# A change to a kernel

A Trainium2 kernel in Tile. Each change is traced through the code before it is run; then its result is given, and at the end why.

## The inputs

From the reference program:

~~~python
D_MODEL = 1024
BATCH = 1
SEQ = 1024
DEPTH = 2
HEAD_DIM = 64
D_ATTN = D_MODEL // 2
ATTN_HEADS = D_ATTN // HEAD_DIM
Q_BLOCK = 128
D_CONV = D_MODEL // 4
CONV_K = 3
D_POOL = D_MODEL // 4
POOL_WINDOWS = (2, 4, 8, 16)
POOL_GROUPS = len(POOL_WINDOWS)
POOL_GROUP_DIM = D_POOL // POOL_GROUPS
POOL_OUT_DIM = D_MODEL // POOL_GROUPS
N_BRANCHES = 3
D_FF = -(-8 * D_MODEL // (3 * 256)) * 256
EPS = 1e-6
IN_SIZES = (D_ATTN, D_ATTN, D_ATTN, ATTN_HEADS, D_CONV, D_CONV, D_CONV, D_POOL, N_BRANCHES * D_MODEL)
D_IN = sum(IN_SIZES)
IN_SPLITS = tuple(int(v) for v in np.cumsum(IN_SIZES)[:-1])
kernel_name = "fox_conv_pool_gated_hybrid"
_drawn_inputs = setup_inputs
def setup_inputs(seed: int = 0) -> dict:
    key = jax.random.key(seed)
    ks = jax.random.split(key, 16)
    nrm = lambda k, shape, fan_in: jax.random.normal(k, shape, jnp.float32) * (fan_in ** -0.5)
    return {
        "x": jax.random.normal(ks[0], (BATCH, SEQ, D_MODEL), jnp.float32),
        "norm_mix_g": 1.0 + 0.02 * jax.random.normal(ks[1], (DEPTH, D_MODEL), jnp.float32),
        "w_in": nrm(ks[2], (DEPTH, D_MODEL, D_IN), D_MODEL),
        "forget_b": jax.random.uniform(ks[3], (DEPTH, ATTN_HEADS), jnp.float32, 2.0, 5.0),
        "q_norm_g": 1.0 + 0.02 * jax.random.normal(ks[4], (DEPTH, HEAD_DIM), jnp.float32),
        "k_norm_g": 1.0 + 0.02 * jax.random.normal(ks[5], (DEPTH, HEAD_DIM), jnp.float32),
        "w_attn_out": nrm(ks[6], (DEPTH, D_ATTN, D_MODEL), D_ATTN),
        "conv_w": nrm(ks[7], (DEPTH, CONV_K, D_CONV), CONV_K),
        "w_conv_out": nrm(ks[8], (DEPTH, D_CONV, D_MODEL), D_CONV),
        "pool_w": nrm(ks[9], (DEPTH, POOL_GROUPS, POOL_GROUP_DIM, POOL_OUT_DIM), POOL_GROUP_DIM),
        "pool_scale": 1.0 + 0.1 * jax.random.normal(ks[10], (DEPTH, D_MODEL), jnp.float32),
        "w_o": nrm(ks[11], (DEPTH, D_MODEL, D_MODEL), D_MODEL),
        "norm_ffn_g": 1.0 + 0.02 * jax.random.normal(ks[12], (DEPTH, D_MODEL), jnp.float32),
        "w_ffn_in": nrm(ks[13], (DEPTH, D_MODEL, 2 * D_FF), D_MODEL),
        "w_ffn_out": nrm(ks[14], (DEPTH, D_FF, D_MODEL), D_FF),
    }
def setup_inputs(seed=0):
    import zlib
    import numpy as np
    out = dict(_drawn_inputs(seed))
    spreads = {}
    factors = {'q_norm_g': 8.0, 'k_norm_g': 8.0, 'norm_ffn_g': 3.173}
    for name, (base, spread) in spreads.items():
        noise = np.random.default_rng([zlib.crc32(name.encode()), seed]).standard_normal(out[name].shape)
        drawn = base * np.exp(spread * noise) if base else spread * noise
        out[name] = __import__('jax').numpy.asarray(drawn.astype(out[name].dtype))
    for name, factor in factors.items():
        out[name] = (out[name] * factor).astype(out[name].dtype)
    return out
~~~

## The kernel

This version passes the check below. Parts that the changes do not touch are left out, as marked.

~~~python
from collections import deque
from contextlib import ExitStack
import concourse.bass as bass
import concourse.tile as tile
from concourse import mybir
from concourse._compat import with_exitstack
from concourse.masks import make_identity
F32 = mybir.dt.float32
F32R = mybir.dt.float32r
AF = mybir.ActivationFunctionType
ALU = mybir.AluOpType
PSUM = bass.MemoryType.PSUM
DRAM = bass.MemoryType.DRAM
P = 128
S = 1024
D = 1024
KT = D // P
NH = 2
HN = S // NH
L = 2
HEADS = 8
HD = 64
PAIRS = HEADS // 2
DIN = 5640
OFF_Q, OFF_K, OFF_V, OFF_F = 0, 512, 1024, 1536
OFF_CX, OFF_CB, OFF_CC, OFF_PX, OFF_G = 1544, 1800, 2056, 2312, 2568
DFF = 2816
FB = DFF // P
EPS = 1e-6
NEG = -1.0e30
GROUPS = [(0, 2), (2, 4), (6, 4), (10, 4), (14, 4), (18, 4)]
LOOK = 2
FINE = 4
GATES = (2, 3, 3, 3, 4)
class Unit:
    def __init__(self, specs, run, fine=1):
        self.specs = specs
        self.fine = fine
        self.run = run
@with_exitstack
def trunk_kernel(ctx: ExitStack, tc: tile.TileContext, x, norm_mix_g, w_in, forget_b, q_norm_g, k_norm_g,
                 w_attn_out, conv_w, w_conv_out, pool_w, pool_scale, w_o, norm_ffn_g, w_ffn_in, w_ffn_out, out):
    nc = tc.nc
    V, A, G, T = nc.vector, nc.scalar, nc.gpsimd, nc.tensor
    const = ctx.enter_context(tc.tile_pool(name="const", bufs=1))
    dr = ctx.enter_context(tc.tile_pool(name="dr", bufs=1, space=DRAM))
    ps = ctx.enter_context(tc.tile_pool(name="ps", bufs=1, space=PSUM))
    idf = const.tile([P, P], F32, name="idf")
    make_identity(nc, idf)
    idr = const.tile([P, P], F32R, name="idr")
    V.tensor_copy(out=idr, in_=idf)
    cst = ExitStack()
    sp_ = cst.enter_context(tc.tile_pool(name="cst", bufs=1))
    stage = sp_.tile([P, P], F32, name="stage")
    maskr = const.tile([P, P], F32R, name="maskr")
    G.memset(stage, 0.0)
    G.affine_select(out=stage, in_=stage, pattern=[[-1, P]], compare_op=ALU.is_ge, fill=NEG, base=0,
                    channel_multiplier=1)
    V.tensor_copy(out=maskr, in_=stage)
    stage1 = sp_.tile([P, P], F32, name="stage1")
    G.memset(stage1, 1.0)
    ones = const.tile([P, P], F32R, name="ones")
    V.tensor_copy(out=ones, in_=stage1)
    stage2 = sp_.tile([P, P], F32, name="stage2")
# ... lines 65 to 67 left out
    bones = const.tile([P, P], F32R, name="bones")
    V.tensor_copy(out=bones, in_=stage2)
    eps8 = const.tile([P, 1], F32, name="eps8")
    G.memset(eps8, EPS * D / P)
    def columns(src, n, name):
        t = const.tile([P, L, n], F32, name=name)
        nc.sync.dma_start(out=t, in_=src.rearrange("l (k p) -> p l k", p=P))
        return t
    x_first = True
    gm = const.tile([P, L, KT], F32, name="gm")
    gf = const.tile([P, L, KT], F32, name="gf")
    psc = const.tile([P, L, KT], F32, name="psc")
    cw = const.tile([P, L, 3, 2], F32, name="cw")
    gq = const.tile([P, L], F32, name="gq")
    gk = const.tile([P, L], F32, name="gk")
    fb = const.tile([HEADS, L], F32, name="fb")
    G.dma_start(out=gm, in_=norm_mix_g.rearrange("l (k p) -> p l k", p=P))
    for e in range(2):
        G.dma_start(out=gq[e * HD:(e + 1) * HD, :], in_=q_norm_g.rearrange("l p -> p l"))
        G.dma_start(out=gk[e * HD:(e + 1) * HD, :], in_=k_norm_g.rearrange("l p -> p l"))
    G.dma_start(out=fb, in_=forget_b.rearrange("l p -> p l"))
    G.dma_start(out=gf, in_=norm_ffn_g.rearrange("l (k p) -> p l k", p=P))
    G.dma_start(out=psc, in_=pool_scale.rearrange("l (k p) -> p l k", p=P))
    for l in range(L):
        G.dma_start(out=cw[:, l], in_=conv_w[l].rearrange("j (c p) -> p j c", p=P))
    gqs = const.tile([P, L], F32, name="gqs")
    V.tensor_scalar(out=gqs, in0=gq, scalar1=HD ** -0.5, scalar2=None, op0=ALU.mult)
    rw = const.tile([P, 2], F32, name="rw")
    icnt = const.tile([P, 2, 16], F32, name="icnt")
    for g in range(4):
        w = 2 << g
        rows = slice((g % 2) * HD, (g % 2 + 1) * HD)
        G.memset(rw[rows, g // 2:g // 2 + 1], 1.0 / w)
        G.memset(icnt[rows, g // 2, :], 1.0 / w)
        for c in range(w - 1):
            G.memset(icnt[rows, g // 2, c:c + 1], 1.0 / (c + 1))
    cst.close()
    wp = ctx.enter_context(tc.tile_pool(name="wp", bufs=4))
    hp = ctx.enter_context(tc.tile_pool(name="hp", bufs=1))
    xs = {}
    def xspill(m, n, src):
        t = dr.tile([P, HN], F32, tag=f"xs{m}{n}", name=f"xs{m}{n}")
        G.dma_start(out=t, in_=src)
        xs[m, n] = t
    plan = deque()
    loaded = deque()
    def load(spec, pool=None, tag="w", size=1024):
        pool, bufs = (wp, 3) if pool is None else (pool, 1)
        src, shape = spec[0:2]
        copies = spec[2] if len(spec) > 2 else 1
        cnt = shape[0] * shape[1]
        raw = wp.tile([P, 1024], F32, tag="wr", name="wr", bufs=2)
        rv = raw[:, 0:cnt]
        step_ = P // copies
        for c in range(copies):
            nc.sync.dma_start(out=rv[c * step_:(c + 1) * step_].rearrange("p (a b) -> p a b", b=shape[-1]), in_=src)
        hi = pool.tile([P, size], F32R, tag=tag + "h", name=tag + "h", bufs=bufs)
        lo = pool.tile([P, size], F32R, tag=tag + "l", name=tag + "l", bufs=bufs)
        A.copy(out=hi[:, 0:cnt], in_=rv)
        V.tensor_tensor(out=lo[:, 0:cnt], in0=rv, in1=hi[:, 0:cnt].bitcast(F32), op=ALU.subtract)
        view = lambda t: t[:, 0:cnt].rearrange("p (a b) -> p a b", b=shape[-1])
        return view(hi), view(lo)
    def load_f(spec):
        src, shape = spec
        raw = wp.tile([P, 1024], F32, tag="wr", name="wr", bufs=2)
        rv = raw[:, 0:KT * HEADS].rearrange("p (a b) -> p a b", b=HEADS)
        nc.sync.dma_start(out=rv, in_=src)
        hi = wp.tile([P, 1024], F32R, tag="wh", name="wh", bufs=3)
        hv = hi.rearrange("p (a b) -> p a b", b=P)
        V.memset(hi.bitcast(F32), 0.0)
        V.tensor_copy(out=hv[:, :, 0:HEADS], in_=rv)
        V.tensor_tensor(out=hv[:, :, 32:32 + HEADS], in0=rv, in1=hv[:, :, 0:HEADS].bitcast(F32), op=ALU.subtract)
        return hv, None
    def prefetch():
        pending = sum(len(u.specs) for u in plan if u in loaded_w)
        for u in plan:
            if u in loaded_w:
                continue
            if pending and pending + len(u.specs) > LOOK:
                break
            loaded_w[u] = [load_f(s) if s[1] == "f" else load(s) for s in u.specs]
            pending += len(u.specs)
    loaded_w = {}
    current = [None]
    def step():
        while True:
            if current[0] is None:
                if not plan:
                    return False
                u = plan[0]
                if u not in loaded_w:
                    prefetch()
                w = loaded_w.pop(u)
                plan.popleft()
                prefetch()
                current[0] = u.run(w)
            try:
                next(current[0])
                run_later()
                return True
            except StopIteration:
                current[0] = None
    later = []
    def defer(fn, steps=3):
        later.append([steps, fn])
    def run_later(all_=False):
        for e in list(later):
            e[0] -= 1
            if e[0] <= 0 or all_:
                later.remove(e)
                e[1]()
    def drain():
        while step():
            pass
        while later:
            run_later(True)
    def wspec(src, rows, c0, cols):
        return (src[rows[0]:rows[1], c0:c0 + cols].rearrange("(k p) m -> p k m", p=P), ((rows[1] - rows[0]) // P, cols))
    wide_tags = ["d0", "d1", "d2", "pv", "qk", "pt", "qk", "pt"]
    dense_tags = [wide_tags]
    dense_at = [0]
    def dbank():
        tags = dense_tags[0]
        t = tags[dense_at[0] % len(tags)]
        dense_at[0] += 1
        return ps.tile([P, HN], F32, tag=t, name="dps", bufs=2 if t in ("qk", "pt") else 1)
    def mm3(dst, ws, rs, start=True, stop=True):
        n = len(ws)
        for k in range(n):
            (wh, wl), (rh, rl) = ws[k], rs[k]
            T.matmul(dst, lhsT=wh, rhs=rh, start=start and k == 0, stop=False)
            T.matmul(dst, lhsT=wh, rhs=rl, start=False, stop=False)
            T.matmul(dst, lhsT=wl, rhs=rh, start=False, stop=stop and k == n - 1)
    def hilo(hi, lo, src, eng=None):
        A.copy(out=hi, in_=src)
        V.tensor_tensor(out=lo, in0=src, in1=hi.bitcast(F32), op=ALU.subtract)
    def rsqrt_rep(pool, psum, inv_n, ytag, ttag):
        y = pool.tile([P, HN], F32, tag=ytag, name="ry")
        t = pool.tile([P, HN], F32, tag=ttag, name="rt")
        A.activation(out=y, in_=psum, func=AF.Ln, scale=inv_n)
        A.activation(out=y, in_=y, func=AF.Exp, scale=-0.5)
        A.activation(out=t, in_=y, func=AF.Square)
        V.scalar_tensor_tensor(out=t, in0=psum, scalar=-0.5 * inv_n, in1=t, op0=ALU.mult, op1=ALU.mult)
        V.scalar_tensor_tensor(out=y, in0=t, scalar=1.5, in1=y, op0=ALU.add, op1=ALU.mult)
        return y
    h = {}
    acc = {}
    def square_acc(pool, m, n, src):
        if m == 0:
            acc[n] = pool.tile([P, HN], F32, tag=f"acc{n}", name=f"acc{n}")
            A.activation(out=acc[n], in_=src, func=AF.Square)
        else:
            t = pool.tile([P, HN], F32, tag="sq", name="sq", bufs=2)
            A.activation(out=t, in_=src, func=AF.Square)
            V.tensor_tensor(out=acc[n], in0=acc[n], in1=t, op=ALU.add)
    def norm(pool, n, xt, g, spill):
        sh = pool.tile([P, HN], F32R, tag="sh", name="sh")
        sl = pool.tile([P, HN], F32R, tag="sl", name="sl")
        A.activation(out=sh, in_=acc[n], func=AF.Identity, bias=eps8[:, 0:1])
        V.scalar_tensor_tensor(out=sl, in0=acc[n], scalar=eps8[:, 0:1], in1=sh.bitcast(F32), op0=ALU.add,
                               op1=ALU.subtract)
        pss = dbank()
        T.matmul(pss, lhsT=ones, rhs=sh, start=True, stop=False)
        T.matmul(pss, lhsT=ones, rhs=sl, start=False, stop=True)
        r = rsqrt_rep(pool, pss, 1.0 / D, "ny", "nt")
        for k in range(KT):
            hf = pool.tile([P, HN], F32, tag="hf", name="hf", bufs=2)
            V.scalar_tensor_tensor(out=hf, in0=xt[k, n], scalar=g[:, k:k + 1], in1=r, op0=ALU.mult, op1=ALU.mult)
            hh = hp.tile([P, HN], F32R, tag=f"hh{k}{n}", name=f"hh{k}{n}")
            hl = hp.tile([P, HN], F32R, tag=f"hl{k}{n}", name=f"hl{k}{n}")
            hilo(hh, hl, hf)
            h[k, n] = (hh, hl)
            if spill:
                xspill(k, n, xt[k, n])
    def rhs_h(n):
        return [h[k, n] for k in range(KT)]
    def proj_unit(spec, evac, order=None):
        def run(w):
            wh, wl = w[0]
            for n in range(NH):
                b = dbank()
                rh = rhs_h(n)
                kf = KT // FINE
                for f in range(FINE):
                    mm3(b, [(wh[:, k, :], wl[:, k, :]) for k in range(f * kf, (f + 1) * kf)], rh[f * kf:(f + 1) * kf],
                        start=f == 0, stop=f == FINE - 1)
                    if f < FINE - 1:
                        yield
                evac(n, b)
                yield
        return Unit([spec], run, FINE)
    def merged_units(units):
        def run(w):
            gens, at = [], 0
            for u in units:
                gens.append(u.run(w[at:at + len(u.specs)]))
                at += len(u.specs)
            for n in range(NH):
                for u, g in zip(units, gens):
                    for _ in range(u.fine):
                        next(g)
                        yield
        return Unit([s for u in units for s in u.specs], run)
    stack = ExitStack()
    xp = stack.enter_context(tc.tile_pool(name="xp", bufs=1))
    def xtile(m, n):
        return xp.tile([P, HN], F32, tag=f"x{m}{n}", name=f"x{m}{n}")
    for n in range(NH):
        xin = [xp.tile([P, D], F32, tag="xin", name="xin", bufs=8) for i in range(4)]
        vs = xp.tile([P, 4], F32, tag="vs", name="vs", bufs=2)
        ys = xp.tile([P, 4], F32, tag="ys", name="ys", bufs=2)
        ts = xp.tile([P, 4], F32, tag="ts", name="ts", bufs=2)
        for i in range(4):
            nc.sync.dma_start(out=xin[i], in_=x[0, (n * 4 + i) * P:(n * 4 + i + 1) * P, :])
            junk = xp.tile([P, D], F32, tag="junk", name="junk", bufs=2)
            A.activation(out=junk, in_=xin[i], func=AF.Square, accum_out=vs[:, i:i + 1])
        V.tensor_scalar(out=vs, in0=vs, scalar1=1.0 / D, scalar2=EPS, op0=ALU.mult, op1=ALU.add)
        A.activation(out=ys, in_=vs, func=AF.Ln)
        A.activation(out=ys, in_=ys, func=AF.Exp, scale=-0.5)
        V.tensor_tensor(out=ts, in0=ys, in1=ys, op=ALU.mult)
        V.scalar_tensor_tensor(out=ts, in0=vs, scalar=-0.5, in1=ts, op0=ALU.mult, op1=ALU.mult)
        V.scalar_tensor_tensor(out=ys, in0=ts, scalar=1.5, in1=ys, op0=ALU.add, op1=ALU.mult)
        for i in range(4):
            V.tensor_scalar(out=xin[i], in0=xin[i], scalar1=ys[:, i:i + 1], scalar2=None, op0=ALU.mult)
        for m in range(KT):
            b = dbank()
            for i in range(4):
                T.transpose(b[:, i * P:(i + 1) * P], xin[i][:, m * P:(m + 1) * P], idf)
            hh = hp.tile([P, HN], F32R, tag=f"hh{m}{n}", name=f"hh{m}{n}")
            hl = hp.tile([P, HN], F32R, tag=f"hl{m}{n}", name=f"hl{m}{n}")
            g = gm[:, 0, m:m + 1]
            A.activation(out=hh, in_=b, func=AF.Identity, scale=g)
            V.scalar_tensor_tensor(out=hl, in0=b, scalar=g, in1=hh.bitcast(F32), op0=ALU.mult, op1=ALU.subtract)
            h[m, n] = (hh, hl)
    for l in range(L):
        stack.close()
        stack = ExitStack()
        ap = stack.enter_context(tc.tile_pool(name=f"ap{l}", bufs=1))
        dense_tags[0] = ["d0", "d1", "pv", "qk", "pt", "qk", "pt"]
        win = w_in[l]
        adr = {}
        tgate, spilled = {}, set()
        negc_dram = dr.tile([HEADS, S], F32, tag="negc", name="negc")
        sp = ap.tile([HEADS, S], F32, tag="lg", name="sp", bufs=3)
        def f_evac(n, b):
            cols = slice(n * HN, (n + 1) * HN)
            z = ap.tile([HEADS, HN], F32, tag="t0", name="z", bufs=2)
            e = ap.tile([HEADS, HN], F32, tag="t1", name="e")
            u = ap.tile([HEADS, HN], F32, tag="t2", name="u")
            ln = ap.tile([HEADS, HN], F32, tag="t3", name="ln")
            A.copy(out=z, in_=b[32:32 + HEADS, :])
            V.scalar_tensor_tensor(out=z, in0=b[0:HEADS, :], scalar=fb[:, l:l + 1], in1=z, op0=ALU.add, op1=ALU.add)
            V.scalar_tensor_tensor(out=e, in0=z, scalar=-1.0, in1=z, op0=ALU.mult, op1=ALU.min)
            A.activation(out=e, in_=e, func=AF.Exp)
            V.tensor_scalar(out=u, in0=e, scalar1=1.0, scalar2=None, op0=ALU.add)
            A.activation(out=ln, in_=u, func=AF.Ln)
            V.scalar_tensor_tensor(out=u, in0=u, scalar=-1.0, in1=e, op0=ALU.add, op1=ALU.subtract)
            V.tensor_tensor(out=ln, in0=ln, in1=u, op=ALU.subtract)
            V.tensor_scalar(out=z, in0=z, scalar1=-1.0, scalar2=0.0, op0=ALU.mult, op1=ALU.max)
            V.tensor_tensor(out=z, in0=z, in1=ln, op=ALU.add)
            V.tensor_tensor_scan(out=sp[:, cols], data0=z, data1=z,
                                 initial=0.0 if n == 0 else sp[:, n * HN - 1:n * HN], op0=ALU.add, op1=ALU.bypass)
            G.dma_start(out=negc_dram[:, cols], in_=sp[:, cols])
        def f_run(w):
            hv, _ = w[0]
            for n in range(NH):
                b = dbank()
                for k in range(KT):
                    T.matmul(b, lhsT=hv[:, k, :], rhs=h[k, n][0], start=k == 0, stop=False)
                    T.matmul(b, lhsT=hv[:, k, :], rhs=h[k, n][1], start=False, stop=k == KT - 1)
                f_evac(n, b)
                yield
        f_unit = Unit([(win[:, OFF_F:OFF_F + HEADS].rearrange("(k p) m -> p k m", p=P), "f")], f_run)
        heads = {}
        def pair_tiles(p):
            d = {}
            for nm in ("ka", "kb", "kl", "va", "vb"):
                d[nm] = ap.tile([P, S], F32R, tag=nm, name=f"{nm}{p}", bufs=2)
            heads[p] = d
        def qk_evac(p, which):
            def evac(n, b):
                if which == "q" and n == 0:
                    pair_tiles(p)
                qf = ap.tile([P, HN], F32, tag="t0", name="qf", bufs=2)
                A.copy(out=qf, in_=b)
                sq = ap.tile([P, HN], F32, tag="t1", name="qsq")
                A.activation(out=sq, in_=b, func=AF.Square)
                sh = ap.tile([P, HN], F32R, tag="t2", name="qsh")
                sl = ap.tile([P, HN], F32R, tag="t3", name="qsl")
                V.tensor_scalar(out=sh, in0=sq, scalar1=EPS, scalar2=None, op0=ALU.add)
                V.scalar_tensor_tensor(out=sl, in0=sq, scalar=EPS, in1=sh.bitcast(F32), op0=ALU.add, op1=ALU.subtract)
                defer(lambda: scale_qk(p, which, n, qf, sh, sl))
            return evac
        def scale_qk(p, which, n, qf, sh, sl):
            d = heads[p]
            cols = slice(n * HN, (n + 1) * HN)
            pss = ps.tile([P, HN], F32, tag="d2", name="pss")
            T.matmul(pss, lhsT=bones, rhs=sh, start=True, stop=False)
            T.matmul(pss, lhsT=bones, rhs=sl, start=False, stop=True)
            r = rsqrt_rep(ap, pss, 1.0 / HD, "t2", "t1")
            gcol = (gqs if which == "q" else gk)[:, l:l + 1]
            V.scalar_tensor_tensor(out=qf, in0=qf, scalar=gcol, in1=r, op0=ALU.mult, op1=ALU.mult)
            lo, hi = slice(0, HD), slice(HD, P)
            if which == "q":
                qa = ap.tile([P, HN], F32R, tag="qa", name="qa", bufs=3)
                qb = ap.tile([P, HN], F32R, tag="qb", name="qb", bufs=3)
                A.copy(out=qa[lo], in_=qf[lo])
                A.copy(out=qb[hi], in_=qf[hi])
                V.tensor_tensor(out=qa[hi], in0=qf[lo], in1=qa[lo].bitcast(F32), op=ALU.subtract)
                V.tensor_tensor(out=qb[lo], in0=qf[hi], in1=qb[hi].bitcast(F32), op=ALU.subtract)
                d["qa", n], d["qb", n] = qa, qb
            else:
                A.copy(out=d["ka"][lo, cols], in_=qf[lo])
                A.copy(out=d["kb"][hi, cols], in_=qf[hi])
                A.copy(out=d["ka"][hi, cols], in_=qf[lo])
                A.copy(out=d["kb"][lo, cols], in_=qf[hi])
                V.tensor_tensor(out=d["kl"][lo, cols], in0=qf[lo], in1=d["ka"][lo, cols].bitcast(F32),
                                op=ALU.subtract)
                V.tensor_tensor(out=d["kl"][hi, cols], in0=qf[hi], in1=d["kb"][hi, cols].bitcast(F32),
                                op=ALU.subtract)
        def v_evac(p):
            def evac(n, b):
                vf = ap.tile([P, HN], F32, tag="t0", name="vf", bufs=2)
                A.copy(out=vf, in_=b)
                defer(lambda: turn_v(p, n, vf), 2)
            return evac
        def turn_v(p, n, vf):
            d = heads[p]
            tb = ps.tile([P, HN], F32, tag="d2", name="vtp")
            for j in range(4):
                T.transpose(tb[:, j * P:(j + 1) * P], vf[:, j * P:(j + 1) * P], idf)
            tv = tb.rearrange("p (j e c) -> p j e c", j=4, e=2)
            for e, nm in enumerate(("va", "vb")):
                dv = d[nm].rearrange("p (j c) -> p j c", c=P)[:, n * 4:(n + 1) * 4, :]
                A.copy(out=dv[:, :, 0:HD], in_=tv[:, :, e, :])
                V.tensor_tensor(out=dv[:, :, HD:P], in0=tv[:, :, e, :], in1=dv[:, :, 0:HD].bitcast(F32),
                                op=ALU.subtract)
        def qkv_units(p):
            return [proj_unit(wspec(win, (0, D), OFF_Q + p * P, P), qk_evac(p, "q")),
                    proj_unit(wspec(win, (0, D), OFF_K + p * P, P), qk_evac(p, "k")),
                    proj_unit(wspec(win, (0, D), OFF_V + p * P, P), v_evac(p))]
        def gate_evac(br, m, pool, bufs, spill):
            def evac(n, b):
                t = pool().tile([P, HN], F32, tag="tg", name="tg", bufs=bufs)
                A.activation(out=t, in_=b, func=AF.Tanh, scale=0.5)
                if spill:
                    td = dr.tile([P, HN], F32, tag=f"td{br}{m}{n}", name="td")
                    G.dma_start(out=td, in_=t)
                    spilled.add((br, m, n))
                    t = td
                tgate[br, m, n] = t
            return evac
        def gate_unit(bm, pool=lambda: ap, bufs=1, spill=True):
            br, m = bm
            return proj_unit(wspec(win, (0, D), OFF_G + br * D + m * P, P), gate_evac(br, m, pool, bufs, spill))
# ... lines 423 to 425 left out
        def load_negc(p):
            for c in range(NH):
                for e in range(2):
                    hrow = negc_dram[2 * p + e:2 * p + e + 1, :]
                    t = ap.tile([P, HN], F32, tag="negcb", name="negcb", bufs=6)
                    nc.sync.dma_start(out=t, in_=hrow[:, c * HN:(c + 1) * HN].broadcast_to([P, HN]))
                    negc[p, e, c] = t
        def chunks(i):
            n_s = (i + 1) * P
            return [(c, c * HN, min(n_s, (c + 1) * HN)) for c in range(-(-n_s // HN))]
        def scores(ch):
# ... lines 437 to 442 left out
            lg = ap.tile([P, S], F32, tag="lg", name="lg", bufs=3)
            mx = ap.tile([P, 4], F32, tag="mx", name="mx", bufs=4)
            for c, c0, c1 in chunks(i):
                qk = ps.tile([P, HN], F32, tag="qk", name="qk", bufs=2)
# ... lines 447 to 462 left out
        def turn(ch, lg):
            p, i, e = ch
            res = []
            for c, c0, c1 in chunks(i):
                n = (c1 - c0) // P
                pt = ps.tile([P, HN], F32, tag="pt", name="pt", bufs=2)
                for j in range(n):
                    T.transpose(pt[:, j * P:(j + 1) * P], lg[:, c0 + j * P:c0 + (j + 1) * P], idf)
                pp = ap.tile([P, 4, 2, P], F32R, tag="pp", name="pp", bufs=3)
# ... lines 472 to 476 left out
        def values(ch, pps):
            p, i, e = ch
            vs = heads[p]["va" if e == 0 else "vb"]
            if e == 0:
                pvs[p, i] = ps.tile([P, 2, 2, P], F32, tag="pv", name="pv")
            pv = pvs[p, i]
            for c, c0, c1 in chunks(i):
                for j in range(c0 // P, c1 // P):
                    T.matmul(pv[:, e], lhsT=vs[:, j * P:(j + 1) * P], rhs=pps[c][:, j - c0 // P], start=j == 0, stop=j == i)
            if e == 0:
                return
            n = i // 4
            if i % 4 == 0:
                afs[p, n] = ap.tile([P, HN], F32, tag="af", name="af")
            af = afs[p, n]
            tmp = ap.tile([HD, 2, 2, P], F32, tag="tmpv", name="tmpv")
            A.copy(out=tmp, in_=pv[HD:P])
            V.tensor_tensor(out=tmp, in0=pv[0:HD], in1=tmp, op=ALU.add)
            for ee in range(2):
                V.tensor_tensor(out=af[ee * HD:(ee + 1) * HD, i % 4 * P:(i % 4 + 1) * P], in0=tmp[:, ee, 0],
                                in1=tmp[:, ee, 1], op=ALU.add)
            if i % 4 == 3:
                at = ap.tile([P, 2, HN], F32R, tag="at", name="at")
                hilo(at[:, 0, :], at[:, 1, :], af)
                adr[p, n] = dr.tile([P, 2, HN], F32R, tag=f"ad{p}{n}", name="ad")
                G.dma_start(out=adr[p, n], in_=at)
        gates = deque((br, m) for br in range(3) for m in range(KT))
        def some_gates(n, **kw):
            return [gate_unit(gates.popleft(), **kw) for _ in range(n)]
        u0 = qkv_units(0)
        first = merged_units([f_unit] + u0[0:2])
        if l == 0:
            plan.append(first)
        else:
            next_first.run = first.run
        plan.append(u0[2])
        plan.extend(some_gates(GATES[0]))
        drain()
        dense_tags[0] = ["d0", "d1"]
        chain = [(p, i, e) for p in range(PAIRS) for i in range(S // P) for e in range(2)]
        total = sum(3 * (i + 2) for i in range(S // P)) * 2
        lgs, pps = {}, {}
        quota = [0.0, 0]
        def fill(ch):
            quota[0] += per_pair * (ch[1] + 2) / total
            while quota[1] < round(quota[0]):
                step()
                quota[1] += 1
        per_pair = 0
        for k in range(len(chain) + 2):
            if k < len(chain):
                ch = chain[k]
                if ch[1] == 0 and ch[2] == 0:
# ... lines 530 to 532 left out
                    if p < PAIRS - 1:
                        q, k_, v = qkv_units(p + 1)
                        us = [q, us[0], k_, us[1], v] + us[2:]
                    plan.extend(us)
                    per_pair = FINE * NH * len(us)
                    quota[:] = [0.0, 0]
# ... lines 539 to 550 left out
        dense_tags[0] = wide_tags
        stack.close()
        stack = ExitStack()
        up_ = stack.enter_context(tc.tile_pool(name=f"up{l}", bufs=1))
        bp = stack.enter_context(tc.tile_pool(name=f"bp{l}", bufs=1))
        cstack = ExitStack()
        cp = cstack.enter_context(tc.tile_pool(name=f"cp{l}", bufs=1))
        a_rhs = {}
        for n in range(NH):
            for p in range(PAIRS):
                t = bp.tile([P, 2, HN], F32R, tag=f"a{p}{n}", name="art")
                G.dma_start(out=t, in_=adr[p, n])
                a_rhs[p, n] = (t[:, 0, :], t[:, 1, :])
        PADW = 16
        def wide(at, name):
            return cp.tile([P, PADW + S], F32, tag=f"c{at}", name=name)
        cu = {}
        cc_t, z_t, cv_t = {}, {}, {}
        def cc_evac(c):
            def evac(n, b):
                if n == 0:
                    cc_t[c] = wide(0, "cc")
                A.copy(out=cc_t[c][:, n * HN:(n + 1) * HN], in_=b)
            return evac
        def cx_evac(c):
            def evac(n, b):
                if n == 0:
                    z_t[c] = wide(1, "z")
                    cv_t[c] = wide(2, "cv")
                    V.memset(z_t[c][:, 0:2], 0.0)
                z, cv = z_t[c], cv_t[c][:, n * HN:(n + 1) * HN]
                o = n * HN
                V.tensor_tensor(out=z[:, 2 + o:2 + o + HN], in0=b, in1=cc_t[c][:, o:o + HN], op=ALU.mult)
                V.tensor_scalar(out=cv, in0=z[:, o:o + HN], scalar1=cw[:, l, 0, c:c + 1], scalar2=None, op0=ALU.mult)
                for j in (1, 2):
                    V.scalar_tensor_tensor(out=cv, in0=z[:, o + j:o + j + HN], scalar=cw[:, l, j, c:c + 1], in1=cv,
                                           op0=ALU.mult, op1=ALU.add)
            return evac
        def cb_evac(c):
            def evac(n, b):
                cv = cv_t[c][:, n * HN:(n + 1) * HN]
                V.tensor_tensor(out=cv, in0=b, in1=cv, op=ALU.mult)
                uh = up_.tile([P, HN], F32R, tag=f"cuh{c}{n}", name="cuh")
                ul = up_.tile([P, HN], F32R, tag=f"cul{c}{n}", name="cul")
                hilo(uh, ul, cv)
                cu[c, n] = (uh, ul)
            return evac
        px_t, pd = {}, {}
        def px_evac(c):
            def evac(n, b):
                if n == 0:
                    px_t[c] = wide(3, "px")
                    V.memset(px_t[c][:, 0:PADW], 0.0)
                A.copy(out=px_t[c][:, PADW + n * HN:PADW + (n + 1) * HN], in_=b)
                if n == 1:
                    sa = wide(4, "sa")
                    sb = wide(5, "sb")
                    V.memset(sa[:, 0:PADW], 0.0)
                    V.memset(sb[:, 0:PADW], 0.0)
                    px = px_t[c]
                    def shift_add(dst, src, sh, rows=slice(0, P)):
                        V.tensor_tensor(out=dst[rows, PADW:], in0=src[rows, PADW:], in1=src[rows, PADW - sh:-sh],
                                        op=ALU.add)
                    up = slice(HD, P)
                    shift_add(sa, px, 1)
                    if c == 0:
                        shift_add(sb, sa, 2, up)
                        res = ((slice(0, HD), sa), (up, sb))
                    else:
                        shift_add(sb, sa, 2)
                        shift_add(sa, sb, 4)
                        shift_add(sb, sa, 8, up)
                        res = ((slice(0, HD), sa), (up, sb))
                    for rows, s in res:
                        V.tensor_tensor(out=s[rows, PADW:PADW + 16], in0=s[rows, PADW:PADW + 16],
                                        in1=icnt[rows, c, :], op=ALU.mult)
                        V.tensor_tensor(out=s[rows, PADW:PADW + 16], in0=s[rows, PADW:PADW + 16],
                                        in1=px[rows, PADW:PADW + 16], op=ALU.subtract)
                        V.scalar_tensor_tensor(out=s[rows, PADW + 16:], in0=s[rows, PADW + 16:],
                                               scalar=rw[rows, c:c + 1], in1=px[rows, PADW + 16:], op0=ALU.mult,
                                               op1=ALU.subtract)
                    for nn in range(NH):
                        sc = slice(PADW + nn * HN, PADW + (nn + 1) * HN)
                        for e, (rows, s) in enumerate(res):
                            t = up_.tile([P, HN], F32R, tag=f"pd{2 * c + e}{nn}", name="pd")
                            orows = up if e == 0 else slice(0, HD)
                            A.copy(out=t[rows], in_=s[rows, sc])
                            V.tensor_tensor(out=t[orows], in0=s[rows, sc], in1=t[rows].bitcast(F32), op=ALU.subtract)
                            pd[2 * c + e, nn] = t
# ... lines 640 to 647 left out
        gp = stack.enter_context(tc.tile_pool(name=f"gp{l}", bufs=1))
        plan.extend(some_gates(len(gates) - 4, pool=lambda: gp, bufs=8))
        plan.extend(some_gates(4, pool=lambda: gp, bufs=8, spill=False))
        def get_t(br, m, n):
            t = tgate[br, m, n]
            if (br, m, n) in spilled:
                s = gp.tile([P, HN], F32, tag="tin", name="tin", bufs=4)
                nc.sync.dma_start(out=s, in_=t)
                return s
            return t
        mg = {}
        side = {}
        def merge_unit(mm):
            specs = [wspec(w_attn_out[l], (0, 512), mm * 2 * P, 2 * P)]
            def run(w):
                wh, wl = w[0]
                if mm % 2 == 0:
                    mh = mm // 2
                    side["c"] = load(wspec(w_conv_out[l], (0, 256), mh * 4 * P, 4 * P), gp, "wc")
                    src = pool_w[l, 2 * mh:2 * mh + 2].rearrange("g c d -> c g d")
                    side["p"] = load((src, (2, 256), 2), gp, "wq", 512)
                (ch, cl), (qh, ql) = side["c"], side["p"]
                for m in (2 * mm, 2 * mm + 1):
                    g = m // 2
                    c2 = slice(m % 2 * P, (m % 2 + 1) * P)
                    c4 = slice(m % 4 * P, (m % 4 + 1) * P)
                    rows = slice((g % 2) * HD, (g % 2 + 1) * HD)
                    for n in range(NH):
                        ts = [get_t(br, m, n) for br in range(3)]
                        ba, bc, bq = dbank(), dbank(), dbank()
                        mm3(ba, [(wh[:, k, c2], wl[:, k, c2]) for k in range(PAIRS)], [a_rhs[k, n] for k in range(PAIRS)])
                        mm3(bc, [(ch[:, k, c4], cl[:, k, c4]) for k in range(2)], [cu[k, n] for k in range(2)])
                        T.matmul(bq, lhsT=qh[:, g % 2, c2], rhs=pd[g, n], start=True, stop=False)
                        T.matmul(bq, lhsT=ql[rows, g % 2, c2], rhs=pd[g, n][rows], start=False, stop=True)
                        sums = []
                        for t, b in zip(ts, (ba, bc, bq)):
                            r = gp.tile([P, HN], F32, tag="mt", name="mt", bufs=4)
                            V.scalar_tensor_tensor(out=r, in0=t, scalar=1.0, in1=b, op0=ALU.add, op1=ALU.mult)
                            sums.append(r)
                        s = sums[0]
                        V.tensor_tensor(out=s, in0=s, in1=sums[1], op=ALU.add)
                        V.scalar_tensor_tensor(out=s, in0=sums[2], scalar=psc[:, l, m:m + 1], in1=s, op0=ALU.mult,
                                               op1=ALU.add)
                        hi = hp.tile([P, HN], F32R, tag=f"hh{m}{n}", name="mgh")
                        lo = hp.tile([P, HN], F32R, tag=f"hl{m}{n}", name="mgl")
                        A.activation(out=hi, in_=s, func=AF.Copy, scale=0.5)
                        V.scalar_tensor_tensor(out=lo, in0=s, scalar=0.5, in1=hi.bitcast(F32), op0=ALU.mult,
                                               op1=ALU.subtract)
                        mg[m, n] = (hi, lo)
                        yield
            return Unit(specs, run)
        for mm in range(4):
            plan.append(merge_unit(mm))
        drain()
        stack.close()
        stack = ExitStack()
        xp = stack.enter_context(tc.tile_pool(name=f"xp{l}", bufs=1))
        tp = stack.enter_context(tc.tile_pool(name=f"tp{l}", bufs=1))
        dense_tags[0] = ["d0", "d1", "d2", "pv", "pt", "pt"]
        xt = {}
        def wo_unit(m, n):
            def run(w):
                wh, wl = w[0]
                xo = tp.tile([P, HN], F32, tag="w0", name="xo", bufs=4)
                if l == 0:
                    xb = tp.tile([P, 4, P], F32, tag="w0", name="xb", bufs=4)
                    nc.sync.dma_start(out=xb, in_=x[0, n * HN:(n + 1) * HN, m * P:(m + 1) * P].rearrange(
                        "(i p) d -> p i d", p=P))
                    xb_ps = ps.tile([P, HN], F32, tag="qk", name="xb_ps", bufs=2)
                    for i in range(4):
                        T.transpose(xb_ps[:, i * P:(i + 1) * P], xb[:, i, :], idf)
                    A.copy(out=xo, in_=xb_ps)
                else:
                    nc.sync.dma_start(out=xo, in_=xs[m, n])
                b = dbank()
                mm3(b, [(wh[:, k, :], wl[:, k, :]) for k in range(KT)], [mg[k, n] for k in range(KT)])
                xt[m, n] = xtile(m, n)
                V.tensor_tensor(out=xt[m, n], in0=b, in1=xo, op=ALU.add)
                square_acc(tp, m, n, xt[m, n])
                yield
            return Unit([wspec(w_o[l], (0, D), m * P, P)], run)
        wfi, wfo = w_ffn_in[l], w_ffn_out[l]
        act = {}
        sil = {}
        def gt_evac(j):
            def evac(n, b):
                sil[n] = tp.tile([P, HN], F32, tag="w0", name="sil", bufs=4)
                A.activation(out=sil[n], in_=b, func=AF.Silu)
                sil[j, n] = sil[n]
            return evac
        def up_evac(j):
            def evac(n, b):
                s = sil[j, n]
                V.tensor_tensor(out=s, in0=b, in1=s, op=ALU.mult)
                ah = tp.tile([P, HN], F32R, tag="ah", name="ah", bufs=10)
                al = tp.tile([P, HN], F32R, tag="al", name="al", bufs=10)
                hilo(ah, al, s)
                act[j, n] = (ah, al)
            return evac
        def ff_units(j):
            return [proj_unit(wspec(wfi, (0, D), j * P, P), gt_evac(j)),
                    proj_unit(wspec(wfi, (0, D), DFF + j * P, P), up_evac(j))]
        def ffo_unit(j0, nj, m0, nm, halves, last):
            def run(w):
                wh, wl = w[0]
                for n in halves:
                    for m in range(m0, m0 + nm):
                        b = dbank()
                        c = slice((m - m0) * P, (m - m0 + 1) * P)
                        mm3(b, [(wh[:, k, c], wl[:, k, c]) for k in range(nj)], [act[j0 + k, n] for k in range(nj)])
                        V.tensor_tensor(out=xt[m, n], in0=b, in1=xt[m, n], op=ALU.add)
                        if last and l < L - 1:
                            square_acc(tp, m, n, xt[m, n])
                        if last and l == L - 1:
                            out_tile(m, n)
                        yield
            return Unit([wspec(wfo, (j0 * P, (j0 + nj) * P), m0 * P, nm * P)], run)
        def out_tile(m, n):
            if m % 2:
                return
            return
        for n in range(NH):
            for m in range(KT):
                plan.append(wo_unit(m, n))
        for m in range(KT):
            step()
        norm(tp, 0, xt, gf[:, l], False)
        for m in range(KT):
            step()
        norm(tp, 1, xt, gf[:, l], False)
        u0 = ff_units(0)
        u1 = ff_units(1)
        plan.append(merged_units([u0[0], u0[1], u1[0]]))
        plan.append(u1[1])
        for gi, (j0, nj) in enumerate(GROUPS):
            if gi + 1 < len(GROUPS):
                plan.extend(ff_units(GROUPS[gi + 1][0]))
                nm = 8 // nj
                for m0 in range(0, KT, min(nm, 4) if nj == 2 else 2):
                    plan.append(ffo_unit(j0, nj, m0, 4 if nj == 2 else 2, range(NH), False))
                for j in range(GROUPS[gi + 1][0] + 1, sum(GROUPS[gi + 1])):
                    plan.extend(ff_units(j))
        drain()
        j0, nj = GROUPS[-1]
        for n in range(NH):
            for m0 in range(0, KT, 2):
                plan.append(ffo_unit(j0, nj, m0, 2, (n,), True))
        if l < L - 1:
            wn = w_in[l + 1]
            next_first = Unit([(wn[:, OFF_F:OFF_F + HEADS].rearrange("(k p) m -> p k m", p=P), "f")]
                              + [wspec(wn, (0, D), c, P) for c in (OFF_Q, OFF_K)], None)
            plan.append(next_first)
        for n in range(NH):
            for m in range(KT):
                step()
            if l < L - 1:
                norm(tp, n, xt, gm[:, l + 1], True)
            else:
                for i in range(4):
                    for mh in range(2):
                        ob = tp.tile([P, HN], F32, tag="w0", name="ob", bufs=4)
# ... lines 809 to 811 left out
                        A.copy(out=ob, in_=b)
                        nc.sync.dma_start(out=out[0, (n * 4 + i) * P:(n * 4 + i + 1) * P, mh * HN:(mh + 1) * HN], in_=ob)
    stack.close()
_INS = ["x", "norm_mix_g", "w_in", "forget_b", "q_norm_g", "k_norm_g", "w_attn_out", "conv_w", "w_conv_out", "pool_w",
        "pool_scale", "w_o", "norm_ffn_g", "w_ffn_in", "w_ffn_out"]
_OUTS = [((1, S, D), "float32")]
def kernel(**inputs):
# ... lines 819 to 822 left out
    from concourse.bass_utils import run_bass_kernel_spmd as _run
    nc = _bacc.Bacc("TRN2", target_bir_lowering=False, num_devices=1)
    arrays, args = {}, []
    for name in _INS:
        a = _np.ascontiguousarray(inputs[name])
        arrays[f"in_{name}_dram"] = a
        args.append(nc.dram_tensor(f"in_{name}_dram", a.shape, _mybir.dt.from_np(a.dtype), kind="ExternalInput").ap())
    for i, (shape, dtype) in enumerate(_OUTS):
        dt = _mybir.dt.from_np(_np.dtype(dtype))
        args.append(nc.dram_tensor(f"out_{i}_dram", shape, dt, kind="ExternalOutput").ap())
# ... lines 833 to 838 left out
~~~

## The check

Each version is built for the chip and then run in the instruction-level simulator with its race detector on. The run must end, and the outputs must be finite and agree with the reference within bounds. A version can fail by a data race, a semaphore race, a deadlock, NaN or inf, wrong values, a read of memory that it has not written, or a refusal by the build. The simulator fills memory that was never written with NaN and refuses most reads of bytes that still belong to an earlier tile. Tile gives a tile its slot at its first write; tiles of one tag take their slots in the order in which the code first writes them, while other ready work may be reordered; a deadlock over slots is found when the kernel is built. The race detector takes semaphore waits and drains, with what follows from them, as order. Queue order serves between TensorE's matmuls and transposes, except in the row-tile case below; on another engine it does not order a compute instruction's write after an earlier compute instruction's read, whatever the distance. It also counts as data races, when nothing orders them, two engines on one PSUM bank and 32-partition quadrant, reads included; two matmuls from different row tiles of one tiling mode into one bank and quadrant; and two Pool instructions in which different Q7 cores both read or both write the same 16 partitions, the cores being counted from each operand's start partition. A wait on an engine's compute instruction covers its earlier compute instructions. Most reads of SBUF or PSUM bytes last written under another tensor's name are refused, padding included.

## Change 1, to the kernel above

~~~diff
--- before.py
+++ after.py
@@ -28,9 +28,11 @@
 FB = DFF // P
 EPS = 1e-6
 NEG = -1.0e30
-GROUPS = [(0, 2), (2, 4), (6, 4), (10, 4), (14, 4), (18, 4)]
+GROUPS = [(0, 2), (2, 5), (7, 5), (12, 5), (17, 5)]
+OUT_COLS = {2: 4, 4: 2, 5: 1}
 LOOK = 2
 FINE = 4
+QDEF = 3
 GATES = (2, 3, 3, 3, 4)
 class Unit:
     def __init__(self, specs, run, fine=1):
@@ -107,7 +109,7 @@
     xs = {}
     def xspill(m, n, src):
         t = dr.tile([P, HN], F32, tag=f"xs{m}{n}", name=f"xs{m}{n}")
-        G.dma_start(out=t, in_=src)
+        nc.sync.dma_start(out=t, in_=src)
         xs[m, n] = t
     plan = deque()
     loaded = deque()
@@ -134,7 +136,7 @@
         nc.sync.dma_start(out=rv, in_=src)
         hi = wp.tile([P, 1024], F32R, tag="wh", name="wh", bufs=3)
         hv = hi.rearrange("p (a b) -> p a b", b=P)
-        V.memset(hi.bitcast(F32), 0.0)
+        G.memset(hi.bitcast(F32), 0.0)
         V.tensor_copy(out=hv[:, :, 0:HEADS], in_=rv)
         V.tensor_tensor(out=hv[:, :, 32:32 + HEADS], in0=rv, in1=hv[:, :, 0:HEADS].bitcast(F32), op=ALU.subtract)
         return hv, None
@@ -198,12 +200,10 @@
             T.matmul(dst, lhsT=wh, rhs=rh, start=start and k == 0, stop=False)
             T.matmul(dst, lhsT=wh, rhs=rl, start=False, stop=False)
             T.matmul(dst, lhsT=wl, rhs=rh, start=False, stop=stop and k == n - 1)
-    def hilo(hi, lo, src, eng=None):
+    def hilo(hi, lo, src, eng=V):
         A.copy(out=hi, in_=src)
-        V.tensor_tensor(out=lo, in0=src, in1=hi.bitcast(F32), op=ALU.subtract)
-    def rsqrt_rep(pool, psum, inv_n, ytag, ttag):
-        y = pool.tile([P, HN], F32, tag=ytag, name="ry")
-        t = pool.tile([P, HN], F32, tag=ttag, name="rt")
+        eng.tensor_tensor(out=lo, in0=src, in1=hi.bitcast(F32), op=ALU.subtract)
+    def rsqrt_rep(y, t, psum, inv_n):
         A.activation(out=y, in_=psum, func=AF.Ln, scale=inv_n)
         A.activation(out=y, in_=y, func=AF.Exp, scale=-0.5)
         A.activation(out=t, in_=y, func=AF.Square)
@@ -219,7 +219,7 @@
         else:
             t = pool.tile([P, HN], F32, tag="sq", name="sq", bufs=2)
             A.activation(out=t, in_=src, func=AF.Square)
-            V.tensor_tensor(out=acc[n], in0=acc[n], in1=t, op=ALU.add)
+            (G if m < 6 else V).tensor_tensor(out=acc[n], in0=acc[n], in1=t, op=ALU.add)
     def norm(pool, n, xt, g, spill):
         sh = pool.tile([P, HN], F32R, tag="sh", name="sh")
         sl = pool.tile([P, HN], F32R, tag="sl", name="sl")
@@ -229,13 +229,15 @@
         pss = dbank()
         T.matmul(pss, lhsT=ones, rhs=sh, start=True, stop=False)
         T.matmul(pss, lhsT=ones, rhs=sl, start=False, stop=True)
-        r = rsqrt_rep(pool, pss, 1.0 / D, "ny", "nt")
+        y = pool.tile([P, HN], F32, tag="ny", name="ny")
+        t = pool.tile([P, HN], F32, tag="nt", name="nt")
+        r = rsqrt_rep(y, t, pss, 1.0 / D)
         for k in range(KT):
             hf = pool.tile([P, HN], F32, tag="hf", name="hf", bufs=2)
             V.scalar_tensor_tensor(out=hf, in0=xt[k, n], scalar=g[:, k:k + 1], in1=r, op0=ALU.mult, op1=ALU.mult)
             hh = hp.tile([P, HN], F32R, tag=f"hh{k}{n}", name=f"hh{k}{n}")
             hl = hp.tile([P, HN], F32R, tag=f"hl{k}{n}", name=f"hl{k}{n}")
-            hilo(hh, hl, hf)
+            hilo(hh, hl, hf, G if k % 2 else V)
             h[k, n] = (hh, hl)
             if spill:
                 xspill(k, n, xt[k, n])
@@ -289,6 +291,7 @@
         V.scalar_tensor_tensor(out=ys, in0=ts, scalar=1.5, in1=ys, op0=ALU.add, op1=ALU.mult)
         for i in range(4):
             V.tensor_scalar(out=xin[i], in0=xin[i], scalar1=ys[:, i:i + 1], scalar2=None, op0=ALU.mult)
+        dense_tags[0] = ["d0", "d1", "d2", "pv", "qk", "pt", "qk", "pt"] if n == 0 else ["pv", "qk", "pt", "qk", "pt"]
         for m in range(KT):
             b = dbank()
             for i in range(4):
@@ -350,21 +353,31 @@
                     pair_tiles(p)
                 qf = ap.tile([P, HN], F32, tag="t0", name="qf", bufs=2)
                 A.copy(out=qf, in_=b)
-                sq = ap.tile([P, HN], F32, tag="t1", name="qsq")
+                if p == 0:
+                    big = ap.tile([P, S], F32, tag="lg", name="qbig", bufs=3)
+                    pair = ap.tile([P, 4, 2, P], F32R, tag="pp", name="qpair", bufs=3).rearrange("p a b c -> p (a b c)")
+                    sq, y, t = big[:, 0:HN], big[:, HN:S], big[:, 0:HN]
+                    sh, sl = pair[:, 0:HN], pair[:, HN:S]
+                else:
+                    sq = ap.tile([P, HN], F32, tag="t1", name="qsq")
+                    sh = ap.tile([P, HN], F32R, tag="t2", name="qsh")
+                    sl = ap.tile([P, HN], F32R, tag="t3", name="qsl")
+                    y = t = None
                 A.activation(out=sq, in_=b, func=AF.Square)
-                sh = ap.tile([P, HN], F32R, tag="t2", name="qsh")
-                sl = ap.tile([P, HN], F32R, tag="t3", name="qsl")
                 V.tensor_scalar(out=sh, in0=sq, scalar1=EPS, scalar2=None, op0=ALU.add)
                 V.scalar_tensor_tensor(out=sl, in0=sq, scalar=EPS, in1=sh.bitcast(F32), op0=ALU.add, op1=ALU.subtract)
-                defer(lambda: scale_qk(p, which, n, qf, sh, sl))
+                defer(lambda: scale_qk(p, which, n, qf, sh, sl, y, t), QDEF)
             return evac
-        def scale_qk(p, which, n, qf, sh, sl):
+        def scale_qk(p, which, n, qf, sh, sl, y, t):
             d = heads[p]
             cols = slice(n * HN, (n + 1) * HN)
             pss = ps.tile([P, HN], F32, tag="d2", name="pss")
             T.matmul(pss, lhsT=bones, rhs=sh, start=True, stop=False)
             T.matmul(pss, lhsT=bones, rhs=sl, start=False, stop=True)
-            r = rsqrt_rep(ap, pss, 1.0 / HD, "t2", "t1")
+            if y is None:
+                y = ap.tile([P, HN], F32, tag="t2", name="ry")
+                t = ap.tile([P, HN], F32, tag="t1", name="rt")
+            r = rsqrt_rep(y, t, pss, 1.0 / HD)
             gcol = (gqs if which == "q" else gk)[:, l:l + 1]
             V.scalar_tensor_tensor(out=qf, in0=qf, scalar=gcol, in1=r, op0=ALU.mult, op1=ALU.mult)
             lo, hi = slice(0, HD), slice(HD, P)
@@ -504,7 +517,7 @@
         def some_gates(n, **kw):
             return [gate_unit(gates.popleft(), **kw) for _ in range(n)]
         u0 = qkv_units(0)
-        first = merged_units([f_unit] + u0[0:2])
+        first = merged_units(u0[0:2] + [f_unit])
         if l == 0:
             plan.append(first)
         else:
@@ -708,9 +721,9 @@
         def wo_unit(m, n):
             def run(w):
                 wh, wl = w[0]
-                xo = tp.tile([P, HN], F32, tag="w0", name="xo", bufs=4)
+                xo = tp.tile([P, HN], F32, tag="al", name="xo", bufs=12)
                 if l == 0:
-                    xb = tp.tile([P, 4, P], F32, tag="w0", name="xb", bufs=4)
+                    xb = tp.tile([P, 4, P], F32, tag="ah", name="xb", bufs=12)
                     nc.sync.dma_start(out=xb, in_=x[0, n * HN:(n + 1) * HN, m * P:(m + 1) * P].rearrange(
                         "(i p) d -> p i d", p=P))
                     xb_ps = ps.tile([P, HN], F32, tag="qk", name="xb_ps", bufs=2)
@@ -739,8 +752,8 @@
             def evac(n, b):
                 s = sil[j, n]
                 V.tensor_tensor(out=s, in0=b, in1=s, op=ALU.mult)
-                ah = tp.tile([P, HN], F32R, tag="ah", name="ah", bufs=10)
-                al = tp.tile([P, HN], F32R, tag="al", name="al", bufs=10)
+                ah = tp.tile([P, HN], F32R, tag="ah", name="ah", bufs=12)
+                al = tp.tile([P, HN], F32R, tag="al", name="al", bufs=12)
                 hilo(ah, al, s)
                 act[j, n] = (ah, al)
             return evac
@@ -782,20 +795,20 @@
         for gi, (j0, nj) in enumerate(GROUPS):
             if gi + 1 < len(GROUPS):
                 plan.extend(ff_units(GROUPS[gi + 1][0]))
-                nm = 8 // nj
-                for m0 in range(0, KT, min(nm, 4) if nj == 2 else 2):
-                    plan.append(ffo_unit(j0, nj, m0, 4 if nj == 2 else 2, range(NH), False))
+                nm = OUT_COLS[nj]
+                for m0 in range(0, KT, nm):
+                    plan.append(ffo_unit(j0, nj, m0, nm, range(NH), False))
                 for j in range(GROUPS[gi + 1][0] + 1, sum(GROUPS[gi + 1])):
                     plan.extend(ff_units(j))
         drain()
         j0, nj = GROUPS[-1]
         for n in range(NH):
-            for m0 in range(0, KT, 2):
-                plan.append(ffo_unit(j0, nj, m0, 2, (n,), True))
+            for m0 in range(0, KT, OUT_COLS[nj]):
+                plan.append(ffo_unit(j0, nj, m0, OUT_COLS[nj], (n,), True))
         if l < L - 1:
             wn = w_in[l + 1]
-            next_first = Unit([(wn[:, OFF_F:OFF_F + HEADS].rearrange("(k p) m -> p k m", p=P), "f")]
-                              + [wspec(wn, (0, D), c, P) for c in (OFF_Q, OFF_K)], None)
+            next_first = Unit([wspec(wn, (0, D), c, P) for c in (OFF_Q, OFF_K)]
+                              + [(wn[:, OFF_F:OFF_F + HEADS].rearrange("(k p) m -> p k m", p=P), "f")], None)
             plan.append(next_first)
         for n in range(NH):
             for m in range(KT):
~~~

### Trace

1. Hunks in order.
- `GROUPS` now has groups of 5, with `OUT_COLS`, `QDEF = 3`: touches tags ah/al and the `ffo_unit` weight shapes.
- `xspill` DMA moves from G to sync; `load_f` memset moves to G.
- `hilo` takes an engine; `rsqrt_rep` takes its tiles; `square_acc` adds on G for m<6; `norm` runs odd-k `hilo` on G.
- Prologue: `dense_tags` set per n.
- `qk_evac`, p==0: scratch from tags lg (bufs 3) and pp (bufs 3); `scale_qk` takes y, t.
- `first` and `next_first` reordered to q, k, f.
- `xo`, `xb` move to tags al, ah; these grow from 10 to 12 slots.
- FFN output loops use `OUT_COLS`.

2. Pool operands. `acc[n]`, `t`, `hf`, `hh`, `hl` and `hi` are all SBUF, so no Pool instruction touches PSUM. Each covers 128 partitions from partition 0, so core k has the same 16 partitions in every operand. `hf` is fp32 and `hl` float32r; the cast restriction for float32r concerns DMAs, and on a Pool `tensor_tensor` with float32r output the Trainium skill does not say. This stays a small open risk of refusal. `xspill` copies F32 to F32, no cast, which is legal on sync. Tile tracks the later read `nc.sync.dma_start(out=xo, in_=xs[m, n])` through the DRAM tile.

3. FFN groups. 2+5+5+5+5 = 22 = FB. Weight for nj=5, nm=1: shape (5,128) = 640 ≤ 1024; nj=2, nm=4: 1024. Live act tiles: group of 5 × 2 halves = 10, plus the first j of the next group (2), issued before the `ffo_unit`s = 12 = bufs. Later j follow the readers. `xo` and `xb` are read inside their own `wo_unit`. In the last loop, nj=5 gives 8 units per n with one yield each, so 8 `step()` calls finish half n before `norm`. Space: 4 more slots × 2 KiB = 8 KiB per partition; the total cannot be formed with lines left out.

4. Prologue banks. Tags d0, d1, d2, pv (1 each), qk, pt (2 each) total 8 banks as before; each `b` is read by `hh`/`hl` directly after its transposes. Nothing is held.

5. Spec order. `first.run` slices `w` as q, k, f, and `next_first` lists OFF_Q, OFF_K, f: they match. The three specs take three wh slots (bufs 3) and two wl slots.

6. Step timeline of `first`. `proj_unit` yields 4 times per half, with evac on the 4th; `f_unit` has fine=1. `run_later()` runs after every step, including the step that defers, so `defer(…, 3)` at step s fires at the end of step s+2.
- Step 4: q evac n=0, writes qf (t0 #1); scale fires at step 6.
- Step 8: k evac n=0, writes qf (t0 #2); scale fires at step 10.
- Step 9: `f_evac(0)`, writes `z` (t0 #3).
- Step 10: `scale_qk` for k, n=0.
- Step 13: q n=1 (t0 #4), scale at 15. Step 17: k n=1 (t0 #5), scale at 19. Step 18: f n=1, z (t0 #6). Step 22: vf.
The new fact: `f_evac` now falls between k's evac and its deferred scale. In the old order f came at steps 1 and 10; k evac was step 9 with scale at 11, so there too f n=1 fell in between, on single-slot t1–t3. That agrees with slots being given at first write with reordering, and needs tracing in the new form.

7. Tag t0, bufs 2. Can `z` wait on a release that depends on it? z#3 needs one free slot: #1 is released by the q scale at step 6. #4 (step 13) needs #2 (scale at step 10) or #3 released; both are earlier code. #2 (scale at 10), #3 and #4 (scale at 15) are released in earlier code than #5 and #6, and #5 (scale at 19) and #6 in earlier code than vf at step 22. No tile waits on later code. Tags t1, t2, t3 for p==0 are now used by `f_evac` only, each read within the call.

8. Tag lg, bufs 3, order of first writes. `sp` is declared early but takes its slot at `V.tensor_tensor_scan(out=sp[:, cols]…)`, step 9. Sequence: big q0 (step 4), big k0 (8), sp (9), big q1 (13), big k1 (17). At step 9 at most q0, k0, sp = 3. big q0 is last read by the `qf` scaling at step 6, so q1 has a slot; k0 is released at step 10, so k1 has one. `sp` is held until the DMA at step 18. Three slots suffice, and attention `lg` tiles come after `drain()`.

9. Tag pp, bufs 3. `pair` is [P,4,2,P] = 1024 columns; `sh` = 0:512, `sl` = 512:1024, both written at evac and last read by the two `bones` matmuls two steps later. At most two are live. The flatten "p a b c -> p (a b c)" is contiguous. Bufs match those in `turn`; float32r matches too.

10. Aliasing in `big`. `sq` = `t` = columns 0:512, `y` = 512:1024. `sq` is read by V for `sh`, `sl`; `A.activation(out=t, in_=y, func=Square)` overwrites it afterwards. That write follows `y`, which follows `pss`, which follows the matmul on `sl`, which follows V's last read of `sq`: a chain of waits orders it. `y` is written by Ln before any read; `t` is the same tensor name, so no stale read.

11. p>0. `y` on t2 and `t` on t1 are allocated after the matmuls, as in the former `rsqrt_rep`: y waits for `sh` (t2), released by the first matmul; t waits for `sq`, released at evac. The next evac is 4 steps away and the scale 2 steps, so order holds.

12. Scan continuity. `initial=sp[:, n*HN-1:n*HN]` for n=1 reads column 511, written at step 9; step 18 follows. The parts of `scores` and `turn` that read `negc`, `lg`, `pp` are left out and untouched by the diff.

13. `dbank` rotation at layer start. With 7 tags, repeated qk/pt have 2 slots; each bank is evacuated before its step ends (q: 4 steps, one bank open at a time). `dense_at` offsets differ, with no bank held across another allocation there. In layer 1, `drain()` runs `next_first` from the plan with the replaced `run`; its weights were prefetched at the last ffo unit: needing three wh slots while that unit holds one, the third load waits only for that unit's matmuls, which need nothing later.

14. `G.memset(hi.bitcast(F32), 0.0)` then V writes columns 0:8 and 32:40 of each block: a write-after-write on one tile across engines, for which Tile emits the wait; the memset covers all 1024 columns the matmul reads.

15. Weighing. No certain fault follows from the printed lines. The riskiest new access is the overwrite of `sq` by `t` inside `big`, closed by the chain through `rhs=sl`; slot counts for lg (3) and ah/al (12) fit exactly. Remaining risks are a build refusal from 8 KiB more SBUF or from float32r output on Pool. The forecast is a pass.

Verdict before the run: it passes the check (chance of passing: 70 in 100).

### Result

The version passed the check.

## Why change 1 passed

A near version deadlocked:

~~~text
DeadlockException: Deadlock detected!
Tile ry_1055 (needed by I-1057, InstActivation from kernel.py::206) is waiting for a slot of tag 't2' of pool 'ap0' (bufs=1); all of that tag's slots are held by qsh_1047.
Tile pss_1144 (needed by I-1145, InstMatmult from kernel.py::374) is waiting for a slot of tag 'd2' of pool 'ps' (bufs=1); all of that tag's slots are held by pss_1052.
Tile qf_1293 (needed by I-1294, InstTensorCopy from kernel.py::354) is waiting for a slot of tag 't0' of pool 'ap0' (bufs=2); all of that tag's slots are held by qf_1044, qf_966.
[cut]
~~~

From that version to this one (the hunks that bear on the fault; 9 others are left out):

~~~diff
--- before.py
+++ after.py
@@ -29,8 +29,9 @@
 EPS = 1e-6
 NEG = -1.0e30
-GROUPS = [(0, 2), (2, 4), (6, 4), (10, 4), (14, 4), (18, 4)]
+GROUPS = [(0, 2), (2, 5), (7, 5), (12, 5), (17, 5)]
+OUT_COLS = {2: 4, 4: 2, 5: 1}
 LOOK = 2
 FINE = 4
-QDEF = 5
+QDEF = 3
 GATES = (2, 3, 3, 3, 4)
 class Unit:
~~~

The weakest place is the single-slot tags `t2` and `d2` on the p>0 path. `qsh` is written on `t2` in `qk_evac`; the deferred `scale_qk` writes `pss` on `d2`, then `ry` on `t2`. The rule comes from the check's statement and the code: tiles of one tag are first written in code order.

`run_later()` also runs in the step that defers, so `QDEF = 3` fires two steps after the evacuation. With `FINE = 4` the next `qk_evac` of that unit is four steps away. The order on `t2` is `qsh`, `ry`, next `qsh`, and each tile waits only on earlier code. The kernel before the change had the same delay through `steps=3`.

The near version has `QDEF = 5`, which fires four steps later, after that step's evacuation. The next half's `qsh` then precedes `ry`. The message shows the cycle: `ry_1055` waits for `t2`, held by `qsh_1047`. The matmul that reads that tile is likely I-1145, which waits for `d2` for `pss_1144`. That slot is held by `pss_1052`, whose readers in `rsqrt_rep` need `ry_1055`. The wait of `qf_1293` on `t0` likely follows from this cycle. A delay of 4 is not run. The simulator pass settles nothing about the chip.

The trace in hindsight. Step 11 decided it: the next evacuation is 4 steps away and the scale 2, using the count of `defer` from step 6. Step 15 named the aliasing in `big` as riskiest; the near version failed at the place step 11 closed.

Step 15 is false in "slot counts for lg (3) … fit exactly": in code order `sp` and one `big` are live together, so two slots, with one spare.

The result settles two doubts for the build and simulator: the float32r output on Pool (step 2) and the extra 8 KiB per partition (step 3). Step 12 set the left-out lines of `scores` and `turn` aside without guessing.

To carry over. When a change sets the delay of deferred work that writes a tile on a single-slot tag shared with its producer, count steps and check that the deferred write comes in code order before the producer's next tile of that tag.
